# A change to a kernel

A Trainium2 kernel in Tile. Each change is traced through the code before it is run; then its result is given, and at the end why.

## The inputs

From the reference program:

~~~python
D_MODEL = 2048
BATCH = 1
SEQ = 256
DEPTH = 2
D_GROUP = D_MODEL // 2
HEAD_DIM = 128
N_MLSTM = D_GROUP // HEAD_DIM
RWKV_HEAD = 64
N_RWKV = D_GROUP // RWKV_HEAD
N_RET = D_GROUP // HEAD_DIM
N_GDN = D_GROUP // HEAD_DIM
RWKV_DECAY_RANK = max(32, int(round(1.8 * D_GROUP ** 0.5 / 32)) * 32)
RWKV_AAA_RANK = RWKV_DECAY_RANK
RWKV_GATE_RANK = max(32, int(round(0.6 * D_GROUP ** 0.8 / 32)) * 32)
CONV_WIDTH = 4
CHUNK = 64
D_FF = ((8 * D_MODEL + 767) // 768) * 256
ALPHA = (2 * DEPTH) ** 0.25
BETA = (8 * DEPTH) ** -0.25
LN_EPS = 1e-5
RWKV_LN_EPS = 64e-5
ROPE_BASE = 10000.0
RET_GAMMA_BASE = 5.0
A_SIZES = (D_GROUP, D_GROUP, D_GROUP, D_GROUP, N_MLSTM, N_MLSTM)
B_SIZES = (D_GROUP, D_GROUP, D_GROUP, RWKV_DECAY_RANK, RWKV_AAA_RANK, RWKV_GATE_RANK)
C_SIZES = (D_GROUP, D_GROUP, D_GROUP, D_GROUP)
D_SIZES = (D_GROUP, D_GROUP, D_GROUP, D_GROUP, N_GDN, N_GDN)
A_COLS = sum(A_SIZES)
B_COLS = sum(B_SIZES)
C_COLS = sum(C_SIZES)
D_COLS = sum(D_SIZES)
~~~

The reference program's inputs, by name, type and shape:

~~~text
x: float32 [1, 256, 2048]
c: float32 [1, 2048]
positions: int32 [1, 256]
ada_w: float32 [2, 2, 2048, 6144]
ada_b: float32 [2, 2, 6144]
ln_g: float32 [2, 2, 2048]
ln_b: float32 [2, 2, 2048]
ab_w_in: float32 [1, 2048, 7472]
ab_w_out: float32 [1, 2048, 2048]
mlstm_conv_w: float32 [1, 4, 2048]
mlstm_gate_b: float32 [1, 16]
mlstm_norm_g: float32 [1, 1024]
rwkv_mu: float32 [1, 3360]
rwkv_w0: float32 [1, 1024]
rwkv_w2: float32 [1, 64, 1024]
rwkv_a0: float32 [1, 1024]
rwkv_a2: float32 [1, 64, 1024]
rwkv_g2: float32 [1, 160, 1024]
rwkv_k_k: float32 [1, 1024]
rwkv_k_a: float32 [1, 1024]
rwkv_r_k: float32 [1, 1024]
rwkv_ln_g: float32 [1, 1024]
rwkv_ln_b: float32 [1, 1024]
cd_w_in: float32 [1, 2048, 8208]
cd_w_out: float32 [1, 2048, 2048]
ret_norm_g: float32 [1, 1024]
gdn_conv_w: float32 [1, 4, 3072]
gdn_a_log: float32 [1, 8]
gdn_dt_bias: float32 [1, 8]
gdn_norm_g: float32 [1, 1024]
ffn_w_gate: float32 [2, 2048, 5632]
ffn_w_up: float32 [2, 2048, 5632]
ffn_w_down: float32 [2, 5632, 2048]
~~~

## The kernel

This version passes the check below. Parts that the changes do not touch are left out, as marked.

~~~python
import math
from contextlib import ExitStack
import numpy as np
import concourse.bass as bass
from concourse import mybir
F32 = mybir.dt.float32
F32R = mybir.dt.float32r
I32 = mybir.dt.int32
AF = mybir.ActivationFunctionType
ALU = mybir.AluOpType
AX = mybir.AxisListType
PSUM = bass.MemoryType.PSUM
DRAM = bass.MemoryType.DRAM
P = 128
T = 256
NT = T // P
D = 2048
KT = D // P
KG = D // 512
DFF = 5632
NFB = DFF // 512
THIRDS = (4, 4, 3)
ALPHA = 4.0 ** 0.25
LN_EPS = 1e-5
DH = 128
DECAY = -math.exp(-0.5)
LEVELS = (2, 4, 8, 16, 32, 64)
COLS = {}
_n = 0
for _name, _w in [("c", 16), ("lng", 64), ("lnb", 64), ("mu_r", 8), ("mu_k", 8), ("mu_v", 8), ("mu_w", 1),
                  ("mu_a", 1), ("mu_g", 1), ("a0", 8), ("k_k", 8), ("k_a", 8), ("r_k", 8), ("rlng", 8),
                  ("rlnb", 8), ("mconv", 64), ("mng", 8), ("gconv", 96), ("retng", 8), ("gdng", 8)]:
    COLS[_name] = (_n, _w)
    _n += _w
NCOLS = _n
CONS = {}
_n = 0
for _name, _w in [("ident", 128), ("cum", 256), ("tr", 128), ("ones", 128), ("sl", 128), ("m2", 128), ("m2t", 128),
                  ("lev", 64 * len(LEVELS)), ("bones", 128), ("hsel", 2), ("freq", 64)]:
    CONS[_name] = (_n, _w)
    _n += _w
NCONS = _n
def constants():
    i = np.arange(P)
    c = np.zeros((P, NCONS), np.float32)
    def put(name, a):
        o, w = CONS[name]
        c[:, o:o + w] = a
    u, t = i[:, None], i[None, :]
    put("ident", np.eye(P))
    after = ((u > 63) & (u <= t)).astype(np.float64) - ((u <= 63) & (u > t))
    before = ((u > 63) & (u < t)).astype(np.float64) - ((u <= 63) & (u >= t))
    put("cum", DECAY * np.concatenate([after, before], 1))
    put("tr", u <= t)
    put("ones", 1.0)
    put("sl", u > t)
    put("m2", (u // 2 == t // 2) & (t <= u))
    put("m2t", (u // 2 == t // 2) & (u <= t))
    lev = []
    for b in LEVELS:
        j = np.arange(64)
        s = (j // b) * 2 * b + j % b
        lev.append((u // (2 * b) == s[None] // (2 * b)) & (u % (2 * b) >= b))
    put("lev", np.concatenate(lev, 1))
    put("bones", u // 64 == t // 64)
    put("hsel", u // 64 == np.arange(2)[None])
    put("freq", (10000.0 ** (-np.arange(64) / 64.0)).astype(np.float32)[None])
    s, t = i[:, None].astype(np.float64), np.arange(T)[None].astype(np.float64)
    ret = np.zeros((8, P, 384), np.float32)
    for h in range(8):
        lg = np.log1p(-np.exp2(-5.0 - h))
        e = np.where(t >= s, np.exp(lg * np.maximum(t - s, 0.0)), 0.0) * DH ** -0.5
        ret[h] = np.concatenate([e, e[:, :P]], 1)
    return c, ret
def blocks(w, columns):
    out = []
    for cols in columns:
        sub = w[:, cols]
        out.append(sub.reshape(-1, 4, P, len(cols)).transpose(0, 2, 1, 3).reshape(-1, P, 4 * len(cols)))
    return np.ascontiguousarray(np.concatenate(out, 0))
def span(a, n):
    return list(range(a, a + n))
def lay_out(x, c, positions, ada_w, ada_b, ln_g, ln_b, ab_w_in, ab_w_out, mlstm_conv_w, mlstm_gate_b, mlstm_norm_g,
# ... lines 84 to 88 left out
    f["x"] = x2
    f["xt"] = np.ascontiguousarray(x2.reshape(T, KT, P).transpose(2, 1, 0)).reshape(P, KT * T)
    f["pos"] = np.ascontiguousarray(positions[0].reshape(NT, P).T)
    cols = np.zeros((P, NCOLS), np.float32)
    def put(name, a):
        o, w = COLS[name]
        cols[:, o:o + w] = a
    def col(v):
        return v.reshape(-1, P).T
    put("c", col(c[0]))
    put("lng", np.concatenate([col(ln_g[l, s]) for l in range(2) for s in range(2)], 1))
    put("lnb", np.concatenate([col(ln_b[l, s]) for l in range(2) for s in range(2)], 1))
    mu = rwkv_mu[0]
    put("mu_r", col(mu[:1024]))
    put("mu_k", col(mu[1024:2048]))
    put("mu_v", col(mu[2048:3072]))
    lr = mu[3072:]
    cols[:64, COLS["mu_w"][0]] = lr[:64]
    cols[:64, COLS["mu_a"][0]] = lr[64:128]
    cols[64:96, COLS["mu_a"][0]] = lr[256:288]
    cols[:, COLS["mu_g"][0]] = lr[128:256]
    for name, a in [("a0", rwkv_a0), ("k_k", rwkv_k_k), ("k_a", rwkv_k_a), ("r_k", rwkv_r_k), ("rlng", rwkv_ln_g),
                    ("rlnb", rwkv_ln_b), ("mng", mlstm_norm_g), ("retng", ret_norm_g), ("gdng", gdn_norm_g)]:
        put(name, col(a[0]))
    put("mconv", mlstm_conv_w[0].reshape(4, 16, P).transpose(2, 1, 0).reshape(P, 64))
    put("gconv", gdn_conv_w[0].reshape(4, 24, P).transpose(2, 1, 0).reshape(P, 96))
    f["cols"] = cols
    f["rows"] = np.concatenate([mlstm_gate_b[0], gdn_a_log[0], gdn_dt_bias[0]])[None]
    f["lnrow"] = np.ascontiguousarray(np.stack([ln_g.reshape(4, D), ln_b.reshape(4, D)], 1).reshape(8, D))
    f["cons"], f["ret"] = constants()
    w = ada_w.reshape(4, D, 3 * D)
    pieces = [span(512 * g, 512) + span(D + 512 * g, 512) for g in range(4)] + [span(2 * D + 1024 * g, 1024) for g in range(2)]
    order = np.array(sum(pieces, []))
    a = w[:, :, order].reshape(4, 8, 2, P, 6, 1024).transpose(0, 4, 1, 3, 2, 5)
    f["ada"] = np.ascontiguousarray(a).reshape(4 * 6 * 8, P, 2048)
    f["adab"] = np.ascontiguousarray(ada_b.reshape(4, 3 * D)[:, order].reshape(24, 1024))
    b0 = 4112
    w = ab_w_in[0]
    low = span(b0 + 3072, 128) + span(b0 + 3328, 32) + span(b0 + 3200, 128) + span(4096, 16)
    f["w_low"] = blocks(w, [low])
    tiles = sum([span(b0 + 1024 * j + 128 * c, 128) for c in range(8) for j in range(3)], [])
    bl = [tiles[512 * i:512 * i + 512] for i in range(6)]
    for g in range(2):
        bl += [span(1024 * j + 512 * g, 512) for j in (0, 1, 3, 2)]
    f["w_ab"] = blocks(w, bl)
    w = cd_w_in[0]
    f["w_z0"] = blocks(w, [span(8192, 16) + span(7168, 256)])
    f["w_z1"] = blocks(w, [span(7168 + 256, 256)])
    bl = [span(4096 + 1024 * j, 512) for j in range(3)]
    bl += [span(4096 + 1024 * j + 512, 512) for j in range(3)] + [span(7168 + 512, 512)]
    for g in range(2):
        bl += [span(1024 * j + 512 * g, 512) for j in (0, 1, 3, 2)]
    f["w_cd"] = blocks(w, bl)
    for name, w in (("o_ab", ab_w_out[0]), ("o_cd", cd_w_out[0])):
        f[name] = np.concatenate([blocks(w[r:r + 1024], [span(512 * n, 512) for n in range(4)]) for r in (1024, 0)], 0)
    gu, dn = [], []
    for l in range(2):
        for j in range(NFB):
            gu += [blocks(ffn_w_gate[l], [span(512 * j, 512)]), blocks(ffn_w_up[l], [span(512 * j, 512)])]
        k0 = 0
        for n in THIRDS:
            dn.append(blocks(ffn_w_down[l][512 * k0:512 * (k0 + n)], [span(512 * j, 512) for j in range(4)]))
            k0 += n
    f["gu"] = np.concatenate(gu, 0)
    f["dn"] = np.concatenate(dn, 0)
    f["lw"] = np.concatenate([rwkv_w2[0], rwkv_w0], 0)
    f["la"] = np.concatenate([rwkv_a2[0], rwkv_g2[0][128:]], 0)
    f["lg"] = np.ascontiguousarray(rwkv_g2[0][:128])
    return f
class Trunk:
    def __init__(self, tc, ins, out, stack):
        self.tc, self.nc, self.ins, self.out = tc, tc.nc, ins, out
        def pool(name, bufs, **kw):
            return stack.enter_context(tc.tile_pool(name=name, bufs=bufs, **kw))
        self.fix = pool("fix", 1)
        self.raw_p = pool("raw", 3)
        self.split_p = pool("split", 3)
        self.h_p = pool("hp", 4)
        self.a_p = pool("ap", 5)
        self.y_p = pool("yp", 3)
        self.acc_p = pool("accp", 1)
        self.mix = pool("mix", 1)
        self.ps_g = pool("psg", 4, space=PSUM)
        self.ps_m = pool("psm", 4, space=PSUM)
        self.dram = pool("scratch", 1, space=DRAM)
        self.n = 0
    def name(self, s):
        self.n += 1
        return f"{s}_{self.n}"
    def bank(self, gemm=False):
        if gemm:
            return self.ps_g.tile([P, 512], F32, tag="g", name=self.name("g"))
        return self.ps_m.tile([P, 512], F32, tag="m", name=self.name("m"))
    def a8(self, shape, dt=F32):
        return self.a_p.tile(shape, dt, tag="a", name=self.name("a"))
    def y8(self, shape):
        return self.y_p.tile(shape, F32, tag="y", name=self.name("y"))
    def q4(self, shape):
        return self.mix.tile(shape, F32, tag="q4", bufs=5, name=self.name("q"))
    def t2(self, shape):
        return self.mix.tile(shape, F32, tag="t2", bufs=4, name=self.name("t"))
    def t1(self, shape):
        return self.mix.tile(shape, F32, tag="t1", bufs=5, name=self.name("s"))
    def own(self, shape, tag, bufs):
        return self.mix.tile(shape, F32, tag=tag, bufs=bufs, name=self.name(tag))
    def tiny(self, shape, tag="tiny", bufs=12):
        return self.mix.tile(shape, F32, tag=tag, bufs=bufs, name=self.name("v"))
    def col(self, name, i=0, rows=P, base=0):
        o, w = COLS[name]
        return self.cols[base:base + rows, o + i:o + i + 1]
    def con(self, name, rows=P):
        o, w = CONS[name]
        return self.cons[:rows, o:o + w]
    def setup(self):
        nc, fix = self.nc, self.fix
        self.cols = fix.tile([P, NCOLS], F32, name="cols_sb")
        nc.sync.dma_start(self.cols[:], self.ins["cols"])
        self.cons = fix.tile([P, NCONS], F32, name="cons_sb")
        nc.sync.dma_start(self.cons[:], self.ins["cons"])
        self.ident = self.con("ident")
        self.sc = fix.tile([P, 16], F32, name="silu_c")
        o = COLS["c"][0]
        nc.scalar.activation(self.sc[:], self.cols[:, o:o + 16], AF.Silu)
        o = COLS["mu_r"][0]
        self.keep = fix.tile([P, 27], F32, name="one_less_mu")
        nc.vector.tensor_scalar(self.keep[:], self.cols[:, o:o + 27], -1.0, 1.0, ALU.mult, ALU.add)
        self.nkk = fix.tile([P, 16], F32, name="minus_kk")
        nc.vector.tensor_scalar(self.nkk[:, 0:8], self.cols[:, COLS["k_k"][0]:COLS["k_k"][0] + 8], -1.0, None, ALU.mult)
        nc.vector.tensor_scalar(self.nkk[:, 8:16], self.cols[:, COLS["k_a"][0]:COLS["k_a"][0] + 8], -1.0, 1.0, ALU.mult, ALU.add)
        self.rows = fix.tile([P, 32], F32, name="rows_sb")
        nc.sync.dma_start(self.rows[:], self.ins["rows"].to_broadcast([P, 32]))
        self.sh = fix.tile([P, 32], F32, name="shift_scale")
        self.ab = fix.tile([P, 32], F32, name="affine")
        self.ada_next = 0
        self.ada_acc = None
    def ada(self, count):
        for _ in range(count):
            if self.ada_next < 192:
                self.ada_unit(self.ada_next)
                self.ada_next += 1
    def ada_unit(self, u):
        nc = self.nc
        piece, i = divmod(u, 8)
        sub, pc = divmod(piece, 6)
        if i == 0:
            self.ada_acc = self.acc_p.tile([P, 1024], F32, tag="acc", name=self.name("acc"))
            nc.gpsimd.memset(self.ada_acc[:], 0.0)
            nc.sync.dma_start(self.ada_acc[0:1, :], self.ins["adab"][piece:piece + 1, :])
            if pc == 4:
                self.gate = self.y8([P, D])
        acc = self.ada_acc
        w = self.raw(self.ins["ada"][u])
        for j in range(2):
            k = 2 * i + j
            nc.vector.scalar_tensor_tensor(acc[:], w[:, 1024 * j:1024 * j + 1024], self.sc[:, k:k + 1], acc[:], ALU.mult, ALU.add)
        if i < 7:
            return
        ones = self.con("ones")
        if pc < 4:
            b = self.bank()
            for j in range(8):
                nc.tensor.matmul(b[:, j:j + 1], acc[:, P * j:P * j + P], ones[:, 0:1], start=True, stop=True)
            s = slice(4 * pc, 4 * pc + 4)
            sh, a = self.sh, self.ab
            nc.vector.tensor_copy(sh[:, s], b[:, 0:4])
            sc = a[:, 4 * pc:4 * pc + 4]
            nc.vector.tensor_scalar(sc, b[:, 4:8], 1.0, None, ALU.add)
            bi = a[:, 16 + 4 * pc:16 + 4 * pc + 4]
            if sub == 0:
                nc.vector.tensor_copy(bi, sh[:, s])
            else:
                og, ob = COLS["lng"][0] + 16 * (sub - 1) + 4 * pc, COLS["lnb"][0] + 16 * (sub - 1) + 4 * pc
                nc.vector.tensor_tensor(bi, self.cols[:, ob:ob + 4], sc, ALU.mult)
                nc.vector.tensor_tensor(bi, bi, sh[:, s], ALU.add)
                nc.vector.tensor_tensor(sc, self.cols[:, og:og + 4], sc, ALU.mult)
        else:
            for j in range(2):
                b = self.bank()
                nc.tensor.matmul(b[:], ones, acc[:, 512 * j:512 * j + 512], start=True, stop=True)
                o = 1024 * (pc - 4) + 512 * j
                nc.vector.tensor_scalar(self.gate[:, o:o + 512], b[:], 1.0, None, ALU.add)
    def raw(self, src):
        w = self.raw_p.tile([P, 2048], F32, tag="raw", name=self.name("raw"))
        self.nc.sync.dma_start(w[:, :src.shape[-1]], src)
        return w
    def split(self, src, n):
        nc = self.nc
        with self.tc.high_priority(offset=2000):
            w = self.raw(src)
            parts = []
            for i in range(2):
                hi = self.split_p.tile([P, 1024], F32R, tag="hi", name=self.name("hi"))
                lo = self.split_p.tile([P, 1024], F32R, tag="lo", name=self.name("lo"))
                ws = w[:, 2 * n * i:2 * n * (i + 1)]
                nc.scalar.activation(hi[:, :2 * n], ws, AF.Copy)
                nc.vector.tensor_tensor(lo[:, :2 * n], ws, hi[:, :2 * n], ALU.subtract)
                parts.append((hi, lo))
        return parts
    def unit(self, src, n, act, banks, start, stop):
        parts = self.split(src, n)
        mm = self.nc.tensor.matmul
        for i in range(2):
            hi, lo = parts[i]
            for t in range(NT):
                ts = slice(P * t, P * t + P)
                for j in range(2):
                    k = 2 * i + j
                    ah, al = act[:, 0, k, ts], act[:, 1, k, ts]
                    wh, wl = hi[:, n * j:n * j + n], lo[:, n * j:n * j + n]
                    o = banks[t][:, :n]
                    first = start and k == 0
                    mm(o, ah, wh, start=first, stop=False)
                    mm(o, ah, wl, start=False, stop=False)
                    mm(o, al, wh, start=False, stop=stop and k == 3)
    def product(self, srcs, n, acts, ada=0.0):
        banks = [self.bank(True) for _ in range(NT)]
        m = len(srcs)
        for i, s in enumerate(srcs):
            self.unit(s, n, acts[i], banks, i == 0, i == m - 1)
            self.fill(ada)
        return banks
    def fill(self, rate):
        self.ada_credit = getattr(self, "ada_credit", 0.0) + rate
        while self.ada_credit >= 0.999 and self.ada_next < self.ada_limit:
            self.ada(1)
            self.ada_credit -= 1.0
    def scaled_into(self, act, k, src, scale):
        self.nc.scalar.activation(act[:, 0, k, :], src, AF.Copy, scale=scale)
        self.nc.vector.scalar_tensor_tensor(act[:, 1, k, :], src, scale, act[:, 0, k, :], ALU.mult, ALU.subtract)
    def into(self, act, ts, src, k=None):
        nc = self.nc
        nc.vector.tensor_copy(act[:, 0, k, ts], src)
        nc.vector.tensor_tensor(act[:, 1, k, ts], src, act[:, 0, k, ts], ALU.subtract)
    def first_h(self, g):
        nc = self.nc
        act = self.h_p.tile([P, 2, 4, T], F32R, tag="h", name=self.name("h"))
        for k2 in range(2):
            h32 = self.t2([P, 2, T])
            x = self.t2([P, 2, T])
            o = (4 * g + 2 * k2) * T
            nc.sync.dma_start(x[:], self.ins["xt"][:, o:o + 2 * T].rearrange("p (k t) -> p k t", k=2))
            for j in range(2):
                k = 4 * g + 2 * k2 + j
                nc.scalar.activation(h32[:, j, :], x[:, j, :], AF.Identity, bias=self.ab[:, 16 + k:17 + k], scale=self.ab[:, k:k + 1])
            self.into(act, slice(0, T), h32[:], slice(2 * k2, 2 * k2 + 2))
        return act
# ... lines 335 to 339 left out
        for _ in range(3):
# ... lines 341 to 359 left out
    def x_block(self, xsrc, t, n):
        xb = self.t2([P, 512])
        self.nc.sync.dma_start(xb[:], xsrc[P * t:P * t + P, 512 * n:512 * n + 512])
        return xb
    def first_sum(self, y, banks, n):
        for t in range(NT):
            self.nc.scalar.activation(y[t][:, 512 * n:512 * n + 512], banks[t][:], AF.Copy)
    def next_sum(self, y, banks, n):
        for t in range(NT):
            o = y[t][:, 512 * n:512 * n + 512]
            self.nc.vector.tensor_tensor(o, banks[t][:], o, ALU.add)
# ... lines 371 to 385 left out
    def norm(self, y, stats, sub):
        nc, v = self.nc, self.nc.vector
        last = sub == 3
        acts = None if last else [self.h_p.tile([P, 2, 4, T], F32R, tag="h", name=self.name("h")) for _ in range(KG)]
# ... lines 390 to 411 left out
        dst = self.out if last else self.dram.tile([T, D], F32, name=self.name("x"))
# ... lines 413 to 425 left out
    def ffn(self, l, x, h):
        nc, sub = self.nc, 2 * l + 1
        gu, dn = self.ins["gu"], self.ins["dn"]
        self.ada_limit = 48 * sub + 48 + 32
        rate = 48.0 / 88 if l == 0 else 16.0 / 64
        y = [self.y8([P, D]) for _ in range(NT)]
        stats = [self.tiny([P, 24], "st", 2) for _ in range(NT)]
        j0 = d0 = 0
        for third, m in enumerate(THIRDS):
            a = []
            for j in range(j0, j0 + m):
                u0 = (l * NFB + j) * 8
                banks = self.product([gu[u0 + i] for i in range(4)], 512, h, rate)
                gs = self.q4([P, NT, 512])
                for t in range(NT):
                    nc.scalar.activation(gs[:, t, :], banks[t][:], AF.Silu)
                banks = self.product([gu[u0 + 4 + i] for i in range(4)], 512, h, rate)
                act = self.a8([P, 2, 4, T], F32R)
                for t in range(NT):
                    nc.vector.tensor_tensor(gs[:, t, :], banks[t][:], gs[:, t, :], ALU.mult)
                    b = self.bank()
                    for k in range(4):
                        nc.tensor.transpose(b[:, P * k:P * k + P], gs[:, t, P * k:P * k + P], self.ident)
                    ts = slice(P * t, P * t + P)
                    bv = b[:].rearrange("p (k t) -> p k t", k=4)
                    nc.scalar.activation(act[:, 0, :, ts], bv, AF.Copy)
                    nc.vector.tensor_tensor(act[:, 1, :, ts], bv, act[:, 0, :, ts], ALU.subtract)
                a.append(act)
            for n in range(4):
                u0 = l * 44 + d0 + n * m
                banks = self.product([dn[u0 + i] for i in range(m)], 512, a, 0.0)
                if third == 0:
                    self.first_sum(y, banks, n)
                elif third == 1:
                    self.next_sum(y, banks, n)
                    self.residual(y, x, n)
                else:
                    self.last_sum(y, banks, n, stats)
            j0 += m
            d0 += 4 * m
        return self.norm(y, stats, sub)
# ... lines 467 to 496 left out
    def keep_upper(self, x, dims, strict):
        self.nc.gpsimd.affine_select(x, x, pattern=[[0, n] for n in dims] + [[1, P]], compare_op=ALU.is_gt if strict else ALU.is_ge,
                                     fill=0.0, base=0, channel_multiplier=-1)
    def unit_diagonal(self, x, n):
        self.nc.gpsimd.affine_select(x, x, pattern=[[0, n], [1, P]], compare_op=ALU.not_equal, fill=1.0, base=0, channel_multiplier=-1)
    def shifted(self, out, src, mu, rows=P):
        o = COLS[mu[0]][0] + mu[1] - COLS["mu_r"][0]
        self.nc.scalar.activation(out, src, AF.Copy, scale=self.keep[:rows, o:o + 1])
        self.nc.vector.scalar_tensor_tensor(out[:, 1:T], src[:, 0:T - 1], self.col(*mu, rows=rows), out[:, 1:T], ALU.mult, ALU.add)
    def rwkv_low(self, banks):
        nc = self.nc
        z = self.q4([P, NT, 288])
        self.g16 = self.fix.tile([P, NT, 16], F32, name="gates")
        for t in range(NT):
            nc.scalar.activation(z[:, t, :], banks[t][:, 0:288], AF.Copy)
            nc.vector.tensor_tensor(self.g16[:, t, :], banks[t][:, 288:304], self.rows[:, 0:16], ALU.add)
        lr = self.q4([P, 3, T])
        self.lr = lr
        b = [self.bank(), self.bank()]
        for t in range(NT):
            nc.tensor.transpose(b[0][:64, P * t:P * t + P], z[:, t, 0:64], self.ident)
            nc.tensor.transpose(b[0][:96, T + P * t:T + P * t + P], z[:, t, 64:160], self.ident)
            nc.tensor.transpose(b[1][:, P * t:P * t + P], z[:, t, 160:288], self.ident)
        self.shifted(lr[:64, 0, :], b[0][:64, 0:T], ("mu_w", 0), 64)
        self.shifted(lr[:96, 1, :], b[0][:96, T:2 * T], ("mu_a", 0), 96)
        self.shifted(lr[:, 2, :], b[1][:, 0:T], ("mu_g", 0))
        nc.vector.memset(lr[64:65, 0, :], 1.0)
        nc.scalar.activation(lr[:64, 0, :], lr[:64, 0, :], AF.Tanh)
        nc.scalar.activation(lr[64:96, 1, :], lr[64:96, 1, :], AF.Sigmoid)
        nc.scalar.activation(lr[:, 2, :], lr[:, 2, :], AF.Sigmoid)
    def rwkv_tiles(self, banks, block):
        nc = self.nc
        zt = []
        for t in range(NT):
            z = self.own([P, 512], "zt", 2)
            nc.scalar.activation(z[:], banks[t][:], AF.Copy)
            zt.append(z)
        for i in range(0, 4, 2):
            b = self.bank()
            for j in range(2):
                for t in range(NT):
                    nc.tensor.transpose(b[:, T * j + P * t:T * j + P * t + P], zt[t][:, P * (i + j):P * (i + j) + P], self.ident)
            for j in range(2):
                c, what = divmod(4 * block + i + j, 3)
                m = self.own([P, T], "z", 4)
                self.shifted(m[:], b[:, T * j:T * j + T], (("mu_r", "mu_k", "mu_v")[what], c))
                self.rkv[c, what] = m
    def rwkv_batch(self, i):
        nc = self.nc
        w = self.q4([P, 3, T])
        s = slice(T * i, T * i + T)
        nc.sync.dma_start(w[:65, 0, :], self.ins["lw"][:, s])
        nc.sync.dma_start(w[:96, 1, :], self.ins["la"][:, s])
        nc.sync.dma_start(w[:, 2, :], self.ins["lg"][:, s])
        b = self.bank()
        for t in range(NT):
            nc.tensor.matmul(b[:, T * t:T * t + T], self.lr[:65, 0, P * t:P * t + P], w[:65, 0, :], start=True, stop=True)
        sg = self.t2([P, NT, T])
        nc.scalar.activation(sg[:], b[:].rearrange("p (t c) -> p t c", t=NT), AF.Sigmoid)
        arbk = self.y8([P, 2, 2, 2, 256])
        return dict(i=i, w=w, sg=sg, ar=arbk[:, 0].rearrange("p c t (x s) -> p c t x s", x=2),
                    bk=arbk[:, 1].rearrange("p c x (t s) -> p c x t s", t=2), vb=self.q4([P, 2, 2, T]), bkt=self.t2([P, 2, 2, P]),
                    rho=self.tiny([P, NT, 4], "rho", 2), scol=self.tiny([P, 2], "scol", 2))
# ... lines 560 to 605 left out
    def rwkv_heads(self, B):
# ... lines 607 to 627 left out
        V = B["vb"][:, 0]
        yb = self.bank()
        s0 = None
# ... lines 631 to 676 left out
        for c in range(2):
            for t in range(NT):
                nc.tensor.transpose(b[:, T * c + P * t:T * c + P * t + P], yn[:, t, P * c:P * c + P], self.ident)
        gb = self.bank()
        for c in range(2):
            cc = 2 * B["i"] + c
            o = self.t1([P, T])
            nc.scalar.activation(o[:], b[:, T * c:T * c + T], AF.Identity, bias=self.col("rlnb", cc), scale=self.col("rlng", cc))
            v.tensor_tensor(o[:], o[:], B["vb"][:, 1, c, :], ALU.add)
            g = gb[:, T * c:T * c + T]
            mm(g, B["w"][:, 2, P * c:P * c + P], self.lr[:, 2, :], start=True, stop=False)
            mm(g, B["w"][64:96, 1, P * c:P * c + P], self.lr[64:96, 1, :], start=False, stop=True)
            v.tensor_tensor(o[:], g, o[:], ALU.mult)
            self.into(self.yT[2 + cc // 4], slice(0, T), o[:], cc % 4)
    def rwkv(self, h, rate):
        self.rkv = {}
        w = self.ins["w_low"]
        self.rwkv_low(self.product([w[i] for i in range(KG)], 304, h, rate))
        w = self.ins["w_ab"]
        B = None
        c = 0
        for blk in range(6):
            self.rwkv_tiles(self.product([w[4 * blk + i] for i in range(KG)], 512, h, rate), blk)
            while c < 8 and 3 * c + 2 < 4 * blk + 4:
                if c % 2 == 0:
                    B = self.rwkv_batch(c // 2)
                self.rwkv_front(B, c)
                if c % 2:
                    if c // 2 % 2 == 0:
                        self.yT[2 + c // 4] = self.a8([P, 2, 4, T], F32R)
                    self.rwkv_heads(B)
                c += 1
    def conv(self, banks, outs, wname, tile0):
        nc, v = self.nc, self.nc.vector
        zt = []
        for t in range(NT):
            z = self.own([P, 512], "zt", 2)
            nc.scalar.activation(z[:], banks[t][:], AF.Copy)
            zt.append(z)
        for i in range(0, 4, 2):
            b = self.bank()
            for j in range(2):
                for t in range(NT):
                    nc.tensor.transpose(b[:, T * j + P * t:T * j + P * t + P], zt[t][:, P * (i + j):P * (i + j) + P], self.ident)
            for j in range(2):
                z = b[:, T * j:T * j + T]
                c = 4 * (tile0 + i + j)
                o = self.t1([P, T])
                nc.scalar.activation(o[:], z, AF.Copy, scale=self.col(wname, c + 3))
                for d in (1, 2, 3):
                    v.scalar_tensor_tensor(o[:, d:T], z[:, 0:T - d], self.col(wname, c + 3 - d), o[:, d:T], ALU.mult, ALU.add)
                out = outs[i + j]
                nc.scalar.activation(out, o[:] if len(out.shape) == 2 else o[:].rearrange("p (t s) -> p t s", t=NT), AF.Silu)
    def heads_out(self, src, act, gname, tile0):
        nc = self.nc
        for i in range(0, 4, 2):
            b = self.bank()
            for j in range(2):
                for t in range(NT):
                    nc.tensor.transpose(b[:, T * j + P * t:T * j + P * t + P], src[:, t, P * (i + j):P * (i + j) + P], self.ident)
            for j in range(2):
                self.scaled_into(act, i + j, b[:, T * j:T * j + T], self.col(gname, tile0 + i + j))
    def mlstm_gates(self):
        nc, v, fix = self.nc, self.nc.vector, self.fix
        f = self.g16[:, :, 8:16]
        self.lf = fix.tile([P, NT, 8], F32, name="log_f")
        sp = self.tiny([P, NT, 8])
        self.softplus_neg(sp[:], f, [P, NT, 8])
        v.tensor_scalar(self.lf[:], f, 0.0, None, ALU.min)
        v.tensor_tensor(self.lf[:], self.lf[:], sp[:], ALU.subtract)
        b = self.bank()
        for t in range(NT):
            nc.tensor.transpose(b[:8, P * t:P * t + P], self.g16[:, t, 0:8], self.ident)
            nc.tensor.transpose(b[:8, T + P * t:T + P * t + P], self.lf[:, t, :], self.ident)
        it = self.t1([8, T])
        v.tensor_copy(it[:], b[:8, 0:T])
        m = self.t1([8, T])
        v.tensor_tensor_scan(m[:], b[:8, T:2 * T], it[:], 0.0, ALU.add, ALU.max)
        self.mneg = fix.tile([8, T], F32, name="minus_m")
        v.tensor_scalar(self.mneg[:], m[:], -1.0, None, ALU.mult)
        b = self.bank()
        for t in range(NT):
            nc.tensor.transpose(b[:, 8 * t:8 * t + 8], self.mneg[:, P * t:P * t + P], self.ident[:8, :8])
        self.emn = fix.tile([P, NT, 8], F32, name="exp_minus_m")
        nc.scalar.activation(self.emn[:], b[:, 0:16].rearrange("p (t h) -> p t h", t=NT), AF.Exp)
    def mlstm_weights(self, h):
# ... lines 763 to 767 left out
        L = self.t1([P, NT, P])
# ... lines 769 to 777 left out
        E = self.t2([P, 3, P])
# ... lines 779 to 787 left out
    def mlstm_group(self, g, w, h, rate):
        nc, v = self.nc, self.nc.vector
        mm = nc.tensor.matmul
        def product(i):
            u = 4 * (6 + 4 * g + i)
            return self.product([w[u + j] for j in range(KG)], 512, h, rate)
        qt, kt = self.q4([P, 4, T]), self.q4([P, 4, T])
        self.conv(product(0), [qt[:, j, :] for j in range(4)], "mconv", 4 * g)
        self.conv(product(1), [kt[:, j, :] for j in range(4)], "mconv", 8 + 4 * g)
        so = self.q4([P, NT, 512])
        for t, b in enumerate(product(2)):
            nc.scalar.activation(so[:, t, :], b[:], AF.Sigmoid)
        va = self.q4([P, NT, 4, P + 1])
        nc.gpsimd.memset(va[:, :, :, P:P + 1], 1.0)
        for t, b in enumerate(product(3)):
            nc.scalar.activation(va[:, t, :, 0:P], b[:].rearrange("p (h d) -> p h d", h=4), AF.Copy)
        nm = self.q4([P, NT, 4, P + 1])
        st = self.tiny([P, NT, 4, 2], "mv", 2)
        for j in range(4):
            E = self.mlstm_weights(4 * g + j)
            b = self.scores(qt[:, j, :], kt[:, j, :])
            v.scalar_tensor_tensor(E[:], b[:, 0:384].rearrange("p (a t) -> p a t", a=3), DH ** -0.5, E[:], ALU.mult, ALU.mult)
            b = self.bank()
            n = P + 1
            mm(b[:, 0:n], E[:, 0, :], va[:, 0, j, :], start=True, stop=True)
            mm(b[:, n:2 * n], E[:, 1, :], va[:, 0, j, :], start=True, stop=False)
            mm(b[:, n:2 * n], E[:, 2, :], va[:, 1, j, :], start=False, stop=True)
            nc.scalar.activation(nm[:, :, j, :], b[:, 0:2 * n].rearrange("p (t d) -> p t d", t=NT), AF.Copy)
            for t in range(NT):
                s6 = self.tiny([P, 6])
                v.bn_stats(s6[:], nm[:, t, j, 0:P])
                v.bn_aggr(st[:, t, j, :], s6[:])
        hs = slice(4 * g, 4 * g + 4)
        r, x, s, mb = (self.tiny([P, NT, 4]) for _ in range(4))
        v.scalar_tensor_tensor(r[:], nm[:, :, :, P], -1.0, nm[:, :, :, P], ALU.mult, ALU.max)
        v.tensor_tensor(r[:], r[:], self.emn[:, :, hs], ALU.max)
        v.reciprocal(r[:], r[:])
        v.tensor_tensor(x[:], r[:], r[:], ALU.mult)
        v.tensor_tensor(x[:], x[:], st[:, :, :, 1], ALU.mult)
        v.tensor_scalar(x[:], x[:], LN_EPS, None, ALU.add)
        self.rsqrt(s[:], x[:], [P, NT, 4])
        v.tensor_tensor(s[:], s[:], r[:], ALU.mult)
        for t in range(NT):
            for j in range(4):
                v.tensor_scalar(nm[:, t, j, 0:P], nm[:, t, j, 0:P], st[:, t, j, 0:1], s[:, t, j:j + 1], ALU.subtract, ALU.mult)
            v.tensor_tensor(so[:, t, :].rearrange("p (h d) -> p h d", h=4), nm[:, t, :, 0:P],
                            so[:, t, :].rearrange("p (h d) -> p h d", h=4), ALU.mult)
        self.yT[g] = self.a8([P, 2, 4, T], F32R)
        self.heads_out(so, self.yT[g], "mng", 4 * g)
    def gdn_gates(self, banks):
        nc, v, fix = self.nc, self.nc.vector, self.fix
        shape = [P, NT, 8]
        self.beta = fix.tile(shape, F32, name="beta")
        self.gl = fix.tile(shape, F32, name="log_alpha")
# ... lines 842 to 856 left out
        self.egc = fix.tile([P, 3, 8], F32, name="exp_sums")
        nc.scalar.activation(self.egc[:], b[:, 0:24].rearrange("p (t h) -> p t h", t=3), AF.Exp)
    def gdn_group(self, g, product, rest):
# ... lines 860 to 898 left out
        for t in range(NT):
            gb = self.bank()
            for j in range(4):
                L = self.own([P, P], "L", 2)
# ... lines 903 to 923 left out
        S = None
        for t in range(NT):
# ... lines 926 to 947 left out
            else:
# ... lines 949 to 953 left out
                S = self.t2([P, 4, P])
# ... lines 955 to 972 left out
    def rotations(self):
        nc, v = self.nc, self.nc.vector
        pi = self.fix.tile([P, NT], I32, name="positions")
        nc.sync.dma_start(pi[:], self.ins["pos"])
        pf = self.fix.tile([P, NT], F32, name="positions_f")
        v.tensor_copy(pf[:], pi[:])
        self.cos = self.fix.tile([P, NT, 64], F32, name="cos")
        self.sin = self.fix.tile([P, NT, 64], F32, name="sin")
        a, k = self.t1([P, NT, 64]), self.t1([P, NT, 64])
        for t in range(NT):
            v.tensor_scalar(a[:, t, :], self.con("freq"), pf[:, t:t + 1], None, ALU.mult)
        magic = 1.5 * 2.0 ** 23
        v.tensor_scalar(k[:], a[:], 1.0 / (2.0 * math.pi), magic, ALU.mult, ALU.add)
# ... lines 986 to 995 left out
        nc.scalar.activation(self.cos[:], a[:], AF.Sin)
    def rotated(self, banks):
        nc, v = self.nc, self.nc.vector
        rt = []
        for t in range(NT):
            z = banks[t][:].rearrange("p (h x d) -> p h x d", h=4, x=2)
            r = self.own([P, 4, 2, 64], "zt", 2)
            cs = self.cos[:, t, :].unsqueeze(1).to_broadcast([P, 4, 64])
            sn = self.sin[:, t, :].unsqueeze(1).to_broadcast([P, 4, 64])
            u, w = self.t1([P, 4, 64]), self.t1([P, 4, 64])
            v.tensor_tensor(r[:, :, 0, :], z[:, :, 0, :], cs, ALU.mult)
            v.tensor_tensor(u[:], z[:, :, 1, :], sn, ALU.mult)
            v.tensor_tensor(r[:, :, 1, :], z[:, :, 0, :], sn, ALU.mult)
            v.tensor_tensor(w[:], z[:, :, 1, :], cs, ALU.mult)
            nc.gpsimd.tensor_tensor(r[:, :, 0, :], r[:, :, 0, :], u[:], ALU.subtract)
            nc.gpsimd.tensor_tensor(r[:, :, 1, :], r[:, :, 1, :], w[:], ALU.add)
            rt.append(r)
        out = self.q4([P, 4, T])
        for i in range(0, 4, 2):
            b = self.bank()
            for j in range(2):
                for t in range(NT):
                    nc.tensor.transpose(b[:, T * j + P * t:T * j + P * t + P], rt[t][:, i + j].rearrange("p x d -> p (x d)"), self.ident)
            nc.scalar.activation(out[:, i:i + 2, :], b[:].rearrange("p (j t) -> p j t", j=2), AF.Copy)
        return out
    def retention_group(self, g, product):
        nc, v = self.nc, self.nc.vector
        mm = nc.tensor.matmul
# ... lines 1024 to 1033 left out
        for j in range(4):
# ... lines 1035 to 1038 left out
            b = self.bank()
            d = slice(P * j, P * j + P)
            mm(b[:, 0:P], tab[:, 0:P], vv[:, 0, d], start=True, stop=True)
            mm(b[:, P:T], tab[:, P:T], vv[:, 0, d], start=True, stop=False)
            mm(b[:, P:T], tab[:, T:T + P], vv[:, 1, d], start=False, stop=True)
            nc.scalar.activation(o[:, :, j, :], b[:, 0:T].rearrange("p (t d) -> p t d", t=NT), AF.Copy)
            for t in range(NT):
                s6 = self.tiny([P, 6])
                v.bn_stats(s6[:], o[:, t, j, :])
                v.bn_aggr(mv[:, t, j, :], s6[:])
        x, s = self.tiny([P, NT, 4]), self.tiny([P, NT, 4])
        v.tensor_scalar(x[:], mv[:, :, :, 1], LN_EPS, None, ALU.add)
        self.rsqrt(s[:], x[:], [P, NT, 4])
        for t in range(NT):
            for j in range(4):
                v.tensor_scalar(o[:, t, j, :], o[:, t, j, :], mv[:, t, j, 0:1], s[:, t, j:j + 1], ALU.subtract, ALU.mult)
            v.tensor_tensor(sg[:, t, :].rearrange("p (h d) -> p h d", h=4), o[:, t],
                            sg[:, t, :].rearrange("p (h d) -> p h d", h=4), ALU.mult)
        self.yT[g] = self.a8([P, 2, 4, T], F32R)
        self.heads_out(sg, self.yT[g], "retng", 4 * g)
    def mixer_ab(self, h, rate):
        self.yT = {}
        self.rwkv(h, rate)
        self.mlstm_gates()
        for g in range(2):
            self.mlstm_group(g, self.ins["w_ab"], h, rate)
    def mixer_cd(self, h, rate):
        self.yT = {}
        w = self.ins["w_z0"]
        self.gdn_gates(self.product([w[i] for i in range(KG)], 272, h, rate))
        self.rotations()
        w = self.ins["w_cd"]
        at = [0]
        def product():
            u = at[0]
            at[0] += KG
            return self.product([w[u + i] for i in range(KG)], 512, h, rate)
        def z23():
            w = self.ins["w_z1"]
            for t, b in enumerate(self.product([w[i] for i in range(KG)], 256, h, rate)):
                self.nc.scalar.activation(self.sz[0][:, t, T:2 * T], b[:, 0:T], AF.Silu)
        def z47():
            self.sz.append(self.q4([P, NT, 512]))
            for t, b in enumerate(product()):
                self.nc.scalar.activation(self.sz[1][:, t, :], b[:], AF.Silu)
        self.gdn_group(0, product, z23)
        self.gdn_group(1, product, z47)
        for g in range(2):
            self.retention_group(g, product)
    def mix_out(self, w, x, sub):
        y = [self.y8([P, D]) for _ in range(NT)]
        stats = [self.tiny([P, 24], "st", 2) for _ in range(NT)]
        for half in range(2):
            acts = [self.yT[2], self.yT[3]] if half == 0 else [self.yT[0], self.yT[1]]
            for n in range(4):
                u = 8 * half + 2 * n
                banks = self.product([w[u], w[u + 1]], 512, acts, 0.0)
                if half == 0:
                    self.first_sum(y, banks, n)
                    self.residual(y, x, n)
                else:
                    self.last_sum(y, banks, n, stats)
        return self.norm(y, stats, sub)
def body(tc, ins, out):
    with ExitStack() as stack:
        k = Trunk(tc, ins, out, stack)
        k.setup()
        k.ada_limit = 32
        h = []
        for g in range(KG):
            k.ada(8)
            h.append(k.first_h(g))
        x = ins["x"]
        k.ada_limit = 80
        k.mixer_ab(h, 48.0 / 59)
        x, h = k.mix_out(ins["o_ab"], x, 0)
        x, h = k.ffn(0, x, h)
        k.ada_limit = 176
        k.mixer_cd(h, 48.0 / 64)
        x, h = k.mix_out(ins["o_cd"], x, 2)
        k.ffn(1, x, h)
OUT = "y_out"
def kernel(**inputs):
    import concourse.bacc as bacc
    import concourse.tile as tile
    from concourse.bass_utils import run_bass_kernel_spmd
    arrays = lay_out(**{k: np.asarray(v) for k, v in inputs.items()})
    nc = bacc.Bacc("TRN2", target_bir_lowering=False, num_devices=1)
    ins = {k: nc.dram_tensor(k, a.shape, mybir.dt.from_np(a.dtype), kind="ExternalInput").ap() for k, a in arrays.items()}
    out = nc.dram_tensor(OUT, (T, D), F32, kind="ExternalOutput").ap()
    with tile.TileContext(nc) as tc:
        body(tc, ins, out)
    r = run_bass_kernel_spmd(nc, [arrays], core_ids=[0])
    return r.results[0][OUT].reshape(1, T, D)
~~~

## The check

Each version is built for the chip and then run in the instruction-level simulator with its race detector on. The run must end, and the outputs must be finite and agree with the reference within bounds. A version can fail by a data race, a semaphore race, a deadlock, NaN or inf, wrong values, a read of memory that it has not written, or a refusal by the build. The simulator fills memory that was never written with NaN and refuses most reads of bytes that still belong to an earlier tile. Tile gives a tile its slot at its first write; tiles of one tag take their slots in the order in which the code first writes them, while other ready work may be reordered; a deadlock over slots is found when the kernel is built. The race detector takes semaphore waits and drains, with what follows from them, as order. Queue order serves between TensorE's matmuls and transposes, except in the row-tile case below; on another engine it does not order a compute instruction's write after an earlier compute instruction's read, whatever the distance. It also counts as data races, when nothing orders them, two engines on one PSUM bank and 32-partition quadrant, reads included; two matmuls from different row tiles of one tiling mode into one bank and quadrant; and two Pool instructions in which different Q7 cores both read or both write the same 16 partitions, the cores being counted from each operand's start partition. A wait on an engine's compute instruction covers its earlier compute instructions. Most reads of SBUF or PSUM bytes last written under another tensor's name are refused, padding included.

## Change 1, to the kernel above

~~~diff
--- before.py
+++ after.py
@@ -27,9 +27,9 @@
 LEVELS = (2, 4, 8, 16, 32, 64)
 COLS = {}
 _n = 0
-for _name, _w in [("c", 16), ("lng", 64), ("lnb", 64), ("mu_r", 8), ("mu_k", 8), ("mu_v", 8), ("mu_w", 1),
+for _name, _w in [("lng", 64), ("lnb", 64), ("mu_r", 8), ("mu_k", 8), ("mu_v", 8), ("mu_w", 1),
                   ("mu_a", 1), ("mu_g", 1), ("a0", 8), ("k_k", 8), ("k_a", 8), ("r_k", 8), ("rlng", 8),
-                  ("rlnb", 8), ("mconv", 64), ("mng", 8), ("gconv", 96), ("retng", 8), ("gdng", 8)]:
+                  ("rlnb", 8), ("mconv", 64), ("mng", 8), ("gconv", 96), ("retng", 8), ("gdng", 8), ("adab", 192)]:
     COLS[_name] = (_n, _w)
     _n += _w
 NCOLS = _n
@@ -95,7 +95,6 @@
         cols[:, o:o + w] = a
     def col(v):
         return v.reshape(-1, P).T
-    put("c", col(c[0]))
     put("lng", np.concatenate([col(ln_g[l, s]) for l in range(2) for s in range(2)], 1))
     put("lnb", np.concatenate([col(ln_b[l, s]) for l in range(2) for s in range(2)], 1))
     mu = rwkv_mu[0]
@@ -112,16 +111,16 @@
         put(name, col(a[0]))
     put("mconv", mlstm_conv_w[0].reshape(4, 16, P).transpose(2, 1, 0).reshape(P, 64))
     put("gconv", gdn_conv_w[0].reshape(4, 24, P).transpose(2, 1, 0).reshape(P, 96))
+    put("adab", ada_b.reshape(4, 3 * KT, P)[:, sum([span(4 * g, 4) + span(KT + 4 * g, 4) for g in range(KG)], []) + span(2 * KT, KT)]
+        .reshape(4 * 3 * KT, P).T)
     f["cols"] = cols
     f["rows"] = np.concatenate([mlstm_gate_b[0], gdn_a_log[0], gdn_dt_bias[0]])[None]
     f["lnrow"] = np.ascontiguousarray(np.stack([ln_g.reshape(4, D), ln_b.reshape(4, D)], 1).reshape(8, D))
     f["cons"], f["ret"] = constants()
-    w = ada_w.reshape(4, D, 3 * D)
-    pieces = [span(512 * g, 512) + span(D + 512 * g, 512) for g in range(4)] + [span(2 * D + 1024 * g, 1024) for g in range(2)]
-    order = np.array(sum(pieces, []))
-    a = w[:, :, order].reshape(4, 8, 2, P, 6, 1024).transpose(0, 4, 1, 3, 2, 5)
-    f["ada"] = np.ascontiguousarray(a).reshape(4 * 6 * 8, P, 2048)
-    f["adab"] = np.ascontiguousarray(ada_b.reshape(4, 3 * D)[:, order].reshape(24, 1024))
+    tiles = sum([span(4 * g, 4) + span(KT + 4 * g, 4) for g in range(KG)], []) + span(2 * KT, KT)
+    w = ada_w.reshape(4, D, 3 * KT, P)[:, :, tiles, :]
+    f["ada"] = np.ascontiguousarray(w.transpose(0, 2, 3, 1)).reshape(4 * 3 * KT, P, D)
+    f["crow"] = np.ascontiguousarray(c)
     b0 = 4112
     w = ab_w_in[0]
     low = span(b0 + 3072, 128) + span(b0 + 3328, 32) + span(b0 + 3200, 128) + span(4096, 16)
@@ -166,7 +165,6 @@
         self.h_p = pool("hp", 4)
         self.a_p = pool("ap", 5)
         self.y_p = pool("yp", 3)
-        self.acc_p = pool("accp", 1)
         self.mix = pool("mix", 1)
         self.ps_g = pool("psg", 4, space=PSUM)
         self.ps_m = pool("psm", 4, space=PSUM)
@@ -206,9 +204,9 @@
         self.cons = fix.tile([P, NCONS], F32, name="cons_sb")
         nc.sync.dma_start(self.cons[:], self.ins["cons"])
         self.ident = self.con("ident")
-        self.sc = fix.tile([P, 16], F32, name="silu_c")
-        o = COLS["c"][0]
-        nc.scalar.activation(self.sc[:], self.cols[:, o:o + 16], AF.Silu)
+        self.sc = fix.tile([P, D], F32, name="silu_c")
+        nc.sync.dma_start(self.sc[:], self.ins["crow"].to_broadcast([P, D]))
+        nc.scalar.activation(self.sc[:], self.sc[:], AF.Silu)
         o = COLS["mu_r"][0]
         self.keep = fix.tile([P, 27], F32, name="one_less_mu")
         nc.vector.tensor_scalar(self.keep[:], self.cols[:, o:o + 27], -1.0, 1.0, ALU.mult, ALU.add)
@@ -219,61 +217,58 @@
         nc.sync.dma_start(self.rows[:], self.ins["rows"].to_broadcast([P, 32]))
         self.sh = fix.tile([P, 32], F32, name="shift_scale")
         self.ab = fix.tile([P, 32], F32, name="affine")
+        self.mod = fix.tile([P, 48], F32, name="modulation")
         self.ada_next = 0
-        self.ada_acc = None
-    def ada(self, count):
+    def ada(self, count, deep=False):
         for _ in range(count):
             if self.ada_next < 192:
-                self.ada_unit(self.ada_next)
+                self.ada_unit(self.ada_next, deep)
                 self.ada_next += 1
-    def ada_unit(self, u):
-        nc = self.nc
-        piece, i = divmod(u, 8)
-        sub, pc = divmod(piece, 6)
-        if i == 0:
-            self.ada_acc = self.acc_p.tile([P, 1024], F32, tag="acc", name=self.name("acc"))
-            nc.gpsimd.memset(self.ada_acc[:], 0.0)
-            nc.sync.dma_start(self.ada_acc[0:1, :], self.ins["adab"][piece:piece + 1, :])
-            if pc == 4:
-                self.gate = self.y8([P, D])
-        acc = self.ada_acc
-        w = self.raw(self.ins["ada"][u])
-        for j in range(2):
-            k = 2 * i + j
-            nc.vector.scalar_tensor_tensor(acc[:], w[:, 1024 * j:1024 * j + 1024], self.sc[:, k:k + 1], acc[:], ALU.mult, ALU.add)
-        if i < 7:
+    def ada_unit(self, u, deep):
+        nc, v = self.nc, self.nc.vector
+        sub, i = divmod(u, 48)
+        src = self.ins["ada"][u]
+        if deep and i % 2:
+            w = self.a8([P, D])
+            nc.sync.dma_start(w[:], src)
+        else:
+            w = self.raw(src)
+        m = self.mod
+        v.scalar_tensor_tensor(w[:], w[:], 1.0, self.sc[:], ALU.mult, ALU.mult, accum_out=m[:, i:i + 1])
+        ob = COLS["adab"][0] + 48 * sub
+        if i < 32:
+            if i % 8 < 7:
+                return
+            g = i // 8
+            s = slice(4 * g, 4 * g + 4)
+            sh, sc, bi = self.sh[:, s], self.ab[:, s], self.ab[:, 16 + 4 * g:20 + 4 * g]
+            v.tensor_tensor(sh, m[:, i - 7:i - 3], self.cols[:, ob + i - 7:ob + i - 3], ALU.add)
+            v.scalar_tensor_tensor(sc, m[:, i - 3:i + 1], 1.0, self.cols[:, ob + i - 3:ob + i + 1], ALU.add, ALU.add)
+            if sub == 0:
+                v.tensor_copy(bi, sh)
+            else:
+                og, ol = COLS["lng"][0] + 16 * (sub - 1) + 4 * g, COLS["lnb"][0] + 16 * (sub - 1) + 4 * g
+                v.tensor_tensor(bi, self.cols[:, ol:ol + 4], sc, ALU.mult)
+                v.tensor_tensor(bi, bi, sh, ALU.add)
+                v.tensor_tensor(sc, self.cols[:, og:og + 4], sc, ALU.mult)
             return
-        ones = self.con("ones")
-        if pc < 4:
+        if i == 32:
+            self.gate = self.y8([P, D])
+        if i % 4 == 3:
+            g1 = self.tiny([P, 4])
+            v.scalar_tensor_tensor(g1[:], m[:, i - 3:i + 1], 1.0, self.cols[:, ob + i - 3:ob + i + 1], ALU.add, ALU.add)
             b = self.bank()
-            for j in range(8):
-                nc.tensor.matmul(b[:, j:j + 1], acc[:, P * j:P * j + P], ones[:, 0:1], start=True, stop=True)
-            s = slice(4 * pc, 4 * pc + 4)
-            sh, a = self.sh, self.ab
-            nc.vector.tensor_copy(sh[:, s], b[:, 0:4])
-            sc = a[:, 4 * pc:4 * pc + 4]
-            nc.vector.tensor_scalar(sc, b[:, 4:8], 1.0, None, ALU.add)
-            bi = a[:, 16 + 4 * pc:16 + 4 * pc + 4]
-            if sub == 0:
-                nc.vector.tensor_copy(bi, sh[:, s])
-            else:
-                og, ob = COLS["lng"][0] + 16 * (sub - 1) + 4 * pc, COLS["lnb"][0] + 16 * (sub - 1) + 4 * pc
-                nc.vector.tensor_tensor(bi, self.cols[:, ob:ob + 4], sc, ALU.mult)
-                nc.vector.tensor_tensor(bi, bi, sh[:, s], ALU.add)
-                nc.vector.tensor_tensor(sc, self.cols[:, og:og + 4], sc, ALU.mult)
-        else:
-            for j in range(2):
-                b = self.bank()
-                nc.tensor.matmul(b[:], ones, acc[:, 512 * j:512 * j + 512], start=True, stop=True)
-                o = 1024 * (pc - 4) + 512 * j
-                nc.vector.tensor_scalar(self.gate[:, o:o + 512], b[:], 1.0, None, ALU.add)
+            for j in range(4):
+                nc.tensor.matmul(b[:, P * j:P * j + P], g1[:, j:j + 1].to_broadcast([P, P]), self.ident, start=True, stop=True)
+            o = P * (i - 35)
+            nc.scalar.activation(self.gate[:, o:o + 512], b[:], AF.Copy)
     def raw(self, src):
         w = self.raw_p.tile([P, 2048], F32, tag="raw", name=self.name("raw"))
         self.nc.sync.dma_start(w[:, :src.shape[-1]], src)
         return w
-    def split(self, src, n):
+    def split(self, src, n, ahead=2000):
         nc = self.nc
-        with self.tc.high_priority(offset=2000):
+        with self.tc.high_priority(offset=ahead):
             w = self.raw(src)
             parts = []
             for i in range(2):
@@ -284,8 +279,8 @@
                 nc.vector.tensor_tensor(lo[:, :2 * n], ws, hi[:, :2 * n], ALU.subtract)
                 parts.append((hi, lo))
         return parts
-    def unit(self, src, n, act, banks, start, stop):
-        parts = self.split(src, n)
+    def unit(self, src, n, act, banks, start, stop, ahead=2000):
+        parts = self.split(src, n, ahead)
         mm = self.nc.tensor.matmul
         for i in range(2):
             hi, lo = parts[i]
@@ -524,13 +519,15 @@
         nc.scalar.activation(lr[:64, 0, :], lr[:64, 0, :], AF.Tanh)
         nc.scalar.activation(lr[64:96, 1, :], lr[64:96, 1, :], AF.Sigmoid)
         nc.scalar.activation(lr[:, 2, :], lr[:, 2, :], AF.Sigmoid)
-    def rwkv_tiles(self, banks, block):
+    def by_tokens(self, banks):
+        zt = []
+        for t in range(NT):
+            z = self.own([P, 512], "zt", 6)
+            self.nc.scalar.activation(z[:], banks[t][:], AF.Copy)
+            zt.append(z)
+        return zt
+    def rwkv_tiles(self, zt, block):
         nc = self.nc
-        zt = []
-        for t in range(NT):
-            z = self.own([P, 512], "zt", 2)
-            nc.scalar.activation(z[:], banks[t][:], AF.Copy)
-            zt.append(z)
         for i in range(0, 4, 2):
             b = self.bank()
             for j in range(2):
@@ -688,15 +685,26 @@
             mm(g, B["w"][64:96, 1, P * c:P * c + P], self.lr[64:96, 1, :], start=False, stop=True)
             v.tensor_tensor(o[:], g, o[:], ALU.mult)
             self.into(self.yT[2 + cc // 4], slice(0, T), o[:], cc % 4)
-    def rwkv(self, h, rate):
+    def first_products(self):
+        w, low = self.ins["w_ab"], self.ins["w_low"]
+        srcs = [[low[i] for i in range(KG)]] + [[w[4 * b + i] for i in range(KG)] for b in range(3)]
+        banks = [[self.bank(p < 2) for _ in range(NT)] for p in range(4)]
+        h = []
+        for g in range(KG):
+            self.ada(8, True)
+            h.append(self.first_h(g))
+            for p in range(4):
+                self.unit(srcs[p][g], 304 if p == 0 else 512, h[g], banks[p], g == 0, g == KG - 1, 0)
+        return h, banks[:1] + [self.by_tokens(b) for b in banks[1:]]
+    def rwkv(self, h, rate, early):
         self.rkv = {}
-        w = self.ins["w_low"]
-        self.rwkv_low(self.product([w[i] for i in range(KG)], 304, h, rate))
+        self.rwkv_low(early[0])
         w = self.ins["w_ab"]
         B = None
         c = 0
         for blk in range(6):
-            self.rwkv_tiles(self.product([w[4 * blk + i] for i in range(KG)], 512, h, rate), blk)
+            zt = early[1 + blk] if blk < 3 else self.by_tokens(self.product([w[4 * blk + i] for i in range(KG)], 512, h, rate))
+            self.rwkv_tiles(zt, blk)
             while c < 8 and 3 * c + 2 < 4 * blk + 4:
                 if c % 2 == 0:
                     B = self.rwkv_batch(c // 2)
@@ -710,7 +718,7 @@
         nc, v = self.nc, self.nc.vector
         zt = []
         for t in range(NT):
-            z = self.own([P, 512], "zt", 2)
+            z = self.own([P, 512], "zt", 6)
             nc.scalar.activation(z[:], banks[t][:], AF.Copy)
             zt.append(z)
         for i in range(0, 4, 2):
@@ -999,7 +1007,7 @@
         rt = []
         for t in range(NT):
             z = banks[t][:].rearrange("p (h x d) -> p h x d", h=4, x=2)
-            r = self.own([P, 4, 2, 64], "zt", 2)
+            r = self.own([P, 4, 2, 64], "zt", 6)
             cs = self.cos[:, t, :].unsqueeze(1).to_broadcast([P, 4, 64])
             sn = self.sin[:, t, :].unsqueeze(1).to_broadcast([P, 4, 64])
             u, w = self.t1([P, 4, 64]), self.t1([P, 4, 64])
@@ -1056,9 +1064,9 @@
                             sg[:, t, :].rearrange("p (h d) -> p h d", h=4), ALU.mult)
         self.yT[g] = self.a8([P, 2, 4, T], F32R)
         self.heads_out(sg, self.yT[g], "retng", 4 * g)
-    def mixer_ab(self, h, rate):
+    def mixer_ab(self, h, rate, early):
         self.yT = {}
-        self.rwkv(h, rate)
+        self.rwkv(h, rate, early)
         self.mlstm_gates()
         for g in range(2):
             self.mlstm_group(g, self.ins["w_ab"], h, rate)
@@ -1104,13 +1112,10 @@
         k = Trunk(tc, ins, out, stack)
         k.setup()
         k.ada_limit = 32
-        h = []
-        for g in range(KG):
-            k.ada(8)
-            h.append(k.first_h(g))
+        h, early = k.first_products()
         x = ins["x"]
         k.ada_limit = 80
-        k.mixer_ab(h, 48.0 / 59)
+        k.mixer_ab(h, 48.0 / 43, early)
         x, h = k.mix_out(ins["o_ab"], x, 0)
         x, h = k.ffn(0, x, h)
         k.ada_limit = 176
@@ -1123,7 +1128,7 @@
     import concourse.tile as tile
     from concourse.bass_utils import run_bass_kernel_spmd
     arrays = lay_out(**{k: np.asarray(v) for k, v in inputs.items()})
-    nc = bacc.Bacc("TRN2", target_bir_lowering=False, num_devices=1)
+    nc = bacc.Bacc("TRN2", target_bir_lowering=False, num_devices=1, dynamic_dma_scratch_size=1024)
     ins = {k: nc.dram_tensor(k, a.shape, mybir.dt.from_np(a.dtype), kind="ExternalInput").ap() for k, a in arrays.items()}
     out = nc.dram_tensor(OUT, (T, D), F32, kind="ExternalOutput").ap()
     with tile.TileContext(nc) as tc:
~~~

### Trace

1. The hunks in order.
- `COLS`: "c" (16) leaves and "adab" (192) enters at the end.
- `lay_out`: `f["ada"]` becomes 192 blocks [P, 2048], `f["crow"]` is new, `f["adab"]` is gone.
- Pool `accp` is removed.
- `setup`: `silu_c` grows to [P, 2048]; `mod` [P, 48] is new.
- `ada_unit`: one accumulating DVE product per unit; half the deep units use tag "a"; gate goes through `g1`, a psm bank and ScalarE.
- `split`/`unit` gain `ahead`.
- `by_tokens`, with tag "zt" going 2 to 6 in three places.
- `first_products` opens eight PSUM banks; `rwkv` takes `early`.
- Rate becomes 48/43; `dynamic_dma_scratch_size=1024`.

2. Column table. `self.keep` takes 27 columns from mu_r: 8+8+8+1+1+1 = 27, still contiguous. No printed line still uses `COLS["c"]`. The "adab" block is filled by `put`: (4,48,P)[:, tiles] reshaped to (192,P) and transposed gives [P,192], which matches the width. Column 48*sub+i holds the bias of tile `tiles[i]`.

3. Weight layout. `ada_w.reshape(4, D, 48, P)[:, :, tiles, :]` then transpose (0,2,3,1) gives [sub, i, p, d]. So unit u = 48*sub+i has row p = output column 128*tiles[i]+p and free index d = input. Multiplying by silu(c)[d], the same on each partition, and summing over d is the wanted dot product. For g=1, i=8..11 are shift tiles 4..7 and i=12..15 are scale tiles 20..23. At i=15 the code reads m[8:12] as shift and m[12:16] as scale, with biases at `ob+8` and `ob+12`. Last: i=31 reads 24:28 and 28:32. All agree, and 1+scale comes from `1.0, ALU.add, ALU.add`.

4. `crow` is (1, 2048), as `c[0]` and BATCH 1 imply, and is broadcast in the same form as `rows`. The DMA writes all of `sc`, then Silu runs in place on ScalarE. Element-aligned in-place access is the same bytes at the same index, and Tile orders DMA, Silu and the DVE readers.

5. Does the accumulating instruction read `mod` before anyone writes it? `accum_out=m[:, i:i+1]` is the only writer. The Trainium skill's Vector engine page describes an accumulator output as a second instruction with no inputs that writes the accumulator out, so stale NaN in `mod` is not folded in. Inputs `w` and `sc` are both SBUF tiles starting at partition 0, so there is no cross-quadrant pair. Output over `w` is elementwise at equal addresses, and this two-source fp32 op has no 2-port mode. Columns 0..31 are all written by units 0..31 before the derived reads at i=7,15,23,31; the same-engine read after write is a tracked dependency that Tile gives a wait.

6. Gate path. At i=35, `g1` = m[32:36]+1+bias. matmul(out, lhsT, rhs) gives out[a,n] = sum over k of g1[k,j]·I[k,n] = g1[n,j], the same on each row a. Output offset is P*(35-35)=0; at i=39 it is 512; at i=47 it is 1536, ending at 2048. The order of tiles 32..47 is the natural column order. The stationary operand is fp32 with a later step of 0 and dim 0 stepping one row, legal as an access pattern; ident is fp32 too. Four start=True matmuls share a bank on disjoint columns, none accumulates afterwards, so cleared bits do no harm. ScalarE reads the bank after all four, ordered by Tile.

7. Banks in `first_products`. Products 0 and 1 take 4 psg slots; 2 and 3 take all 4 psm slots. Could anything inside the g loop need a psm bank? Units 0..31 return before `self.bank()`, `first_h` uses only t2 and h, `split` uses none. So no wait for a fifth bank arises. Eight groups are open, each in its own bank, so no `first_mm` clears another's bits. Start is g==0 with k==0, stop is g==3 with k==3.

8. After the loop, `by_tokens` empties banks[1..3]: 6 zt tiles, exactly 6 slots. `rwkv_low` then needs two psm banks, freed by copies that depend only on zt slots, all free. Blocks 0, 1, 2 read zt pairs; block 3's `by_tokens` writes zt tile 7, whose slot was released by block 0's transposes, earlier in code. Block 3's product needs psg slots freed by `rwkv_low` and the copy of banks[1]. Product 0 writes columns 0:304 and `rwkv_low` reads up to 304, no unwritten column.

9. Slots for "a" and "y". The deep tile is 2048*4 = 8192 bytes, the same as [P,2,4,T] at 4 bytes. Each is dead after its one DVE instruction, so 5 slots rotate through 16 units and are free before `yT`. h takes 4 slots of 4. Gate 0 comes at unit 32, in block 3, after two `arbk` tiles whose heads are already emitted; `mix_out` then holds two y plus gate = 3. Gate 1 at unit 80 follows the norm of sub 0 in code. `rwkv_heads` and `norm` are partly left out, but the gate stays one slot of three, as before.

10. Rates. Blocks 3..5 give 12 fills and mLSTM 32, total 44. At fill 43 the credit reaches 48, so units 32..79 are done before `mix_out`'s norm needs sub 1's affine. Leftover credit of about 1.1 is capped by `ada_limit` 80 and spent in the FFN. There, third 1's residual comes after 64 fills, about 34 units, well past unit 95. In the last FFN, 64*0.25 = 16 units reach 191 in time. Overwriting `sh`, `ab` and `mod` follows their readers in code.

11. `g1` takes a "tiny" slot of 12, and is freed by PE right after; its bank is freed by the copy. No printed code holds four psm banks across a product. `gdn_group` and `retention_group` are partly left out, and cannot be followed there.

12. Space. Added: 8128 (silu_c) + 8192 (zt, 4×2048) + 704 (cols) + 192 (mod) = 17216. Removed: 4096 (acc). Net 13120 bytes. The skill's SBUF page gives 16 KiB reserved for descriptors; cutting to 1024 returns 15360 bytes, more than the growth. Every printed DMA is issued from `nc.sync`, which needs no such ring.

13. Weighing up: layout, indices, slots and banks all close. The riskiest new access is the psm pool being fully occupied in `first_products`, closed by the `return` under `if i < 32`. Next is `accum_out` into unwritten `mod`, closed by the accumulator read having no inputs. What remains is builder acceptance of the zero-step stationary operand and unseen lines. The forecast is a pass.

Verdict before the run: it passes the check (chance of passing: 84 in 100).

### Result

The version passed the check. It also gave the right result on a Trainium2 chip.

## Why change 1 passed

A near version deadlocked:

~~~text
DeadlockException: Deadlock detected!
Tile s0_339_1817 (needed by I-1818, InstMemset from kernel.py::654) is waiting for a slot of tag 's0' of pool 'mix' (bufs=1); all of that tag's slots are held by s0_236_1292.
Tile zt_170_924 (needed by I-925, InstActivation from kernel.py::527) is waiting for a slot of tag 'zt' of pool 'mix' (bufs=2); all of that tag's slots are held by zt_145_846, zt_146_848.
Tile m_143_828 (needed by I-830, InstMatmult from kernel.py::512) is waiting for a slot of tag 'm' of pool 'psm' (bufs=4); all of that tag's slots are held by m_5_105, m_6_106, m_7_107, m_8_108.
[cut]
~~~

From that version to this one:

~~~diff
--- before.py
+++ after.py
@@ -520,11 +520,13 @@
         nc.scalar.activation(lr[64:96, 1, :], lr[64:96, 1, :], AF.Sigmoid)
         nc.scalar.activation(lr[:, 2, :], lr[:, 2, :], AF.Sigmoid)
-    def rwkv_tiles(self, banks, block):
+    def by_tokens(self, banks):
+        zt = []
+        for t in range(NT):
+            z = self.own([P, 512], "zt", 6)
+            self.nc.scalar.activation(z[:], banks[t][:], AF.Copy)
+            zt.append(z)
+        return zt
+    def rwkv_tiles(self, zt, block):
         nc = self.nc
-        zt = []
-        for t in range(NT):
-            z = self.own([P, 512], "zt", 2)
-            nc.scalar.activation(z[:], banks[t][:], AF.Copy)
-            zt.append(z)
         for i in range(0, 4, 2):
             b = self.bank()
@@ -694,5 +696,5 @@
             for p in range(4):
                 self.unit(srcs[p][g], 304 if p == 0 else 512, h[g], banks[p], g == 0, g == KG - 1, 0)
-        return h, banks
+        return h, banks[:1] + [self.by_tokens(b) for b in banks[1:]]
     def rwkv(self, h, rate, early):
         self.rkv = {}
@@ -702,6 +704,6 @@
         c = 0
         for blk in range(6):
-            banks = early[1 + blk] if blk < 3 else self.product([w[4 * blk + i] for i in range(KG)], 512, h, rate)
-            self.rwkv_tiles(banks, blk)
+            zt = early[1 + blk] if blk < 3 else self.by_tokens(self.product([w[4 * blk + i] for i in range(KG)], 512, h, rate))
+            self.rwkv_tiles(zt, blk)
             while c < 8 and 3 * c + 2 < 4 * blk + 4:
                 if c % 2 == 0:
@@ -717,5 +719,5 @@
         zt = []
         for t in range(NT):
-            z = self.own([P, 512], "zt", 2)
+            z = self.own([P, 512], "zt", 6)
             nc.scalar.activation(z[:], banks[t][:], AF.Copy)
             zt.append(z)
@@ -1006,5 +1008,5 @@
         for t in range(NT):
             z = banks[t][:].rearrange("p (h x d) -> p h x d", h=4, x=2)
-            r = self.own([P, 4, 2, 64], "zt", 2)
+            r = self.own([P, 4, 2, 64], "zt", 6)
             cs = self.cos[:, t, :].unsqueeze(1).to_broadcast([P, 4, 64])
             sn = self.sin[:, t, :].unsqueeze(1).to_broadcast([P, 4, 64])
~~~

`first_products` opens eight banks. Products 2 and 3 take all four slots of psm tag "m", and the next code to ask for "m" banks, `rwkv_low`, wants two more: `b = [self.bank(), self.bank()]`. The return line keeps this right: `banks[:1] + [self.by_tokens(b) for b in banks[1:]]` copies products 1 to 3 out first. That makes 3 × 2 = 6 "zt" tiles for 6 slots, so every copy can run before any transpose frees one.

The near version returned bare `banks`, with 2 "zt" slots and the copies inside `rwkv_tiles`. Its message fits: `m_143_828` waits while `m_5_105` to `m_8_108` hold "m". Names 1 to 4 are the psg banks, so 5 to 8 are products 2 and 3, read by blocks 1 and 2. Their first copy, line 527 in `rwkv_tiles`, needs `zt_170_924`, while `zt_145_846` and `zt_146_848` of block 0 hold both slots. Block 0's transposes need an "m" bank, and these are first written after `m_143_828`. That closes the cycle. The "s0" wait is likely a consequence; its lines are left out.

The rule on first writes in code order is the checker's, and the slot holders come from the message. Inside the g loop no further "m" bank is asked for, since units 0 to 31 return before `self.bank()`.

The trace in hindsight. The forecast was right. Steps 7 and 8 decided it: all four psm slots taken, then "6 zt tiles, exactly 6 slots" before `rwkv_low`.

Step 10 is false in "about 34 units". After 64 FFN fills, 64 × 48/88 = 34.9, plus the 1.1 left over, gives 36 units, so unit 115 is done; the margin past unit 95 stands.

Step 11 is false in "No printed code holds four psm banks across a product": `first_products` holds `m_5` to `m_8` from their first writes in round g = 0 to the end of its 16 `unit` calls, and step 7 itself has all four psm slots taken there.

Step 12's reading of `dynamic_dma_scratch_size` was a guess. Steps 9 and 11 leaned on left-out lines. The result settles that the zero-step stationary operand, the space and `accum_out` are accepted and right.

To carry over. When accumulators are parked in every slot of a PSUM tag that later code also uses, check that each can be copied out, with enough destination slots, before the next first write of that tag in code order.
